# A change to a kernel

A Trainium2 kernel in raw Bass. Each change is traced through the code before it is run; then its result is given, and at the end why.

## The inputs

From the reference program:

~~~python
D_MODEL = 2048
BATCH = 1
SEQ = 512
DEPTH = 1
DEC_BATCH = 8
DEC_SEQ = 4
PAST_LEN = 4096
PAGE_SIZE = 128
N_META = 16
H_A = 4
DH_A = 128
D_A = H_A * DH_A
H_IDX = 16
D_IDX = 64
TOPK_MAX = 256
N_BUCKETS = 32
MAX_DIST = 128
Q_BLOCK = 128
H_B = 12
P_B = 64
D_B = H_B * P_B
N_B = 128
G_B = 2
CONV_W = 4
CONV_B = D_B + 2 * G_B * N_B
H_C = 6
DK_C = 128
DV_C = 128
D_C = H_C * DV_C
CONV_C = 2 * H_C * DK_C + H_C * DV_C
D_MIX = D_A + D_B + D_C
D_FF = 4 * D_MODEL
CHUNK = 64
EPS = 1e-6
ATTN_SCALE = DH_A ** -0.5
IDX_SCALE = (H_IDX * D_IDX) ** -0.5
SPLIT_SIZES = (D_A, D_A, D_A, H_IDX * D_IDX, D_IDX, H_IDX, D_B, CONV_B, H_B, CONV_C, D_C, H_C, H_C)
N_IN = sum(SPLIT_SIZES)
kernel_name = "hybrid_dsa_ssd_gdn_decode_step"
~~~

The reference program's inputs, by name, type and shape:

~~~text
x_prompt: float32 [1, 512, 2048]
x_sample: float32 [8, 4, 2048]
cache_k: float32 [1, 320, 128, 4, 128]
cache_v: float32 [1, 320, 128, 4, 128]
cache_kidx: float32 [1, 320, 128, 64]
page_table: int32 [8, 32]
state_ssm_conv: float32 [1, 8, 3, 1280]
state_ssm: float32 [1, 8, 12, 64, 128]
state_gdn_conv: float32 [1, 8, 3, 2304]
state_gdn: float32 [1, 8, 6, 128, 128]
meta_tokens: float32 [16, 2048]
rel_bias: float32 [32, 4]
norm_mix: float32 [1, 2048]
w_in: float32 [1, 2048, 7784]
q_norm: float32 [1, 128]
k_norm: float32 [1, 128]
ssm_conv_w: float32 [1, 4, 1280]
ssm_conv_b: float32 [1, 1280]
ssm_dt_bias: float32 [1, 12]
ssm_A_log: float32 [1, 12]
ssm_D: float32 [1, 12]
ssm_norm: float32 [1, 768]
gdn_conv_w: float32 [1, 4, 2304]
gdn_dt_bias: float32 [1, 6]
gdn_A_log: float32 [1, 6]
gdn_norm: float32 [1, 128]
w_out: float32 [1, 2048, 2048]
norm_mlp: float32 [1, 2048]
w_up: float32 [1, 2048, 8192]
w_down: float32 [1, 8192, 2048]
~~~

## The kernel

This version passes the check below. Parts that the changes do not touch are left out, as marked.

~~~python
from collections import namedtuple
from contextlib import ExitStack
import numpy as np
import concourse.bass as bass
from concourse import mybir
F32 = mybir.dt.float32
U32 = mybir.dt.uint32
I32 = mybir.dt.int32
ALU = mybir.AluOpType
ACT = mybir.ActivationFunctionType
AX = mybir.AxisListType
AP = bass.AP
P = 128
D = 2048
KT = D // P
SEQ, META = 512, 16
TP = SEQ + META
DB, DT = 8, 4
TS = DB * DT
TOK = TP + TS
HALF = TOK // 2
NT = [128, 128, 128, 128, TOK - 512]
TAIL = NT[4]
TAILP = TP - 512
HA, DH = 4, 128
DA = HA * DH
HI, DI = 16, 64
HB, PB, NB = 12, 64, 128
# ... lines 29 to 35 left out
TOPP, TOPS = 128, 256
# ... lines 37 to 39 left out
NEG = -1e30
TAKEN = -3e38
# ... lines 42 to 82 left out
CHUNK_W = 2048
# ... lines 84 to 86 left out
def constants():
    r = np.arange(P)
    block = np.where(r < TAILP, 0, 1 + (r - TAILP) // DT)
# ... lines 90 to 104 left out
    return {
# ... lines 106 to 112 left out
        "c_causal": np.where(r[:, None] >= r[None, :], 0.0, NEG).astype(f),
# ... lines 114 to 116 left out
def tile_rows(i):
# ... lines 118 to 121 left out
    return [(0, TAILP, "x_prompt", SEQ - TAILP), (TAILP, TS, "x_sample", 0)]
# ... lines 123 to 229 left out
def project_in(nc, dram, sb, plan, tag, banks, side=None, front=None):
# ... lines 231 to 233 left out
    with ExitStack() as ctx:
        sem = lambda n: ctx.enter_context(nc.semaphore(f"{tag}_{n}"))
        stage = ctx.enter_context(nc.sbuf_tensor(f"{tag}_stage", [P, 4, CH], F32))
        ps = [ctx.enter_context(nc.psum_tensor(f"{tag}_ps{n}", [P, CH], F32)) for n in range(banks)]
# ... lines 238 to 290 left out
        def _(pe):
            if front:
                front.tensor(pe)
            for n, ld in enumerate(loads):
# ... lines 295 to 301 left out
                if ld.kind == "F":
                    for k in range(KT):
                        wait_for_split(k)
                        for a, x in ((0, 0), (0, 1), (1, 0)):
                            for y in range(2):
# ... lines 307 to 309 left out
                                ins = pe.matmul(ps[(b + y) % banks][:, 0:HALF], piece(a, k), f32r(h[:, x, k, two_halves(y)]),
                                                start=first, stop=last)
                                if last:
                                    ins.then_inc(product, 1)
                        if side and k == KT // 2 - 1:
                            side.tensor(pe, 2 * n)
                else:
                    for m in range(5):
                        tok = slice(P * m, P * (m + 1)) if m < 4 else slice(TOK - P, TOK)
                        for k in range(4):
# ... lines 320 to 323 left out
                            for a, x in ((0, 0), (1, 0), (0, 1)):
# ... lines 325 to 327 left out
                                ins = pe.matmul(ps[(b + m) % banks][:, 0:w], f32r(h[:, x, ld.k0 + k, tok]), piece(a, k),
                                                start=first, stop=last)
                        if ld.step == 3:
                            ins.then_inc(product, 1)
                        elif m == 4:
                            ins.then_inc(stepped, 1)
# ... lines 334 to 421 left out
class Chain:
    def __init__(self, eng, sem):
        self.eng, self.sem, self.n = eng, sem, 0
    def __call__(self, ins):
        self.n += 1
        ins.then_inc(self.sem, 1)
# ... lines 428 to 433 left out
YW = XW - 3
def convolve(nc, dram, sb):
    with ExitStack() as ctx:
        sem = lambda n: ctx.enter_context(nc.semaphore(n))
        sbuf = lambda n, s: ctx.enter_context(nc.sbuf_tensor(n, s, F32))
        R = 4
# ... lines 440 to 454 left out
        nth = {f: n for n, f in enumerate(turned_f)}
        before = lambda f: sum(g < f for g in turned_f)
# ... lines 457 to 475 left out
        def _(pool):
# ... lines 477 to 481 left out
            for f in range(NCONV):
                x, own = xp[:, f % R], xp[:, f % R, RAW:XW].rearrange("p (b c) -> p b c", c=7)
                new = x[:, 3 + TP:RAW].rearrange("p (b c) -> p b c", c=DT)
# ... lines 485 to 489 left out
                pool.tensor_copy(last3[:, f % R, 0:3], x[:, TP:TP + 3])
# ... lines 491 to 493 left out
        def _(act):
            def silu(f):
# ... lines 496 to 500 left out
                act.activation(dest(f)[:, 0:TP], y[:, f % 2, 0:TP], ACT.Silu)
                own = y[:, f % 2, RAW:RAW + DB * 7 - 3]
                src = AP(tensor=own.tensor, offset=own.offset, ap=[list(own.ap[0]), [7, DB], [1, DT]])
                act.activation(dest(f)[:, TP:TOK].rearrange("p (b t) -> p b t", t=DT), src, ACT.Silu
                               ).then_inc(act_ready, 1)
            def small_copy(f):
                act.wait_ge(turned, nth[f] + 1)
                act.activation(sb["tm"][0:TAIL, 4, nth[f] * P:(nth[f] + 1) * P], small[nth[f] % 2][0:TAIL, :], ACT.Copy
                               ).then_inc(small_out, 1)
            act.wait_ge(par_in, 32)
            for f in range(NCONV + 2):
# ... lines 512 to 519 left out
                if f >= 2 and f - 2 in nth:
                    small_copy(f - 2)
        @block.vector
        def _(dve):
            step = Chain(dve, chain)
            def big_copy(f):
                n = nth[f]
# ... lines 527 to 533 left out
            for f in range(NCONV + 2):
                if f < NCONV:
                    dve.wait_ge(first, f + 1)
                    for i in range(1, 4):
                        ins = dve.scalar_tensor_tensor(out=y[:, f % 2, :], in0=xp[:, f % R, i:i + YW],
                                                       scalar=par[:, f, i:i + 1], in1=y[:, f % 2, :],
                                                       op0=ALU.mult, op1=ALU.add)
                        if i < 3:
                            step(ins)
                    ins.then_inc(conv, 1)
                if f >= 2 and f - 2 in nth:
# ... lines 545 to 548 left out
        def _(pe):
            ident = sb["ident"]
            def turn(f):
                n = nth[f]
# ... lines 553 to 559 left out
            for f in range(NCONV + 1):
# ... lines 561 to 565 left out
                if f >= 1 and f - 1 in nth:
# ... lines 567 to 569 left out
def gates(nc, dram, consts, sb):
    with ExitStack() as ctx:
# ... lines 572 to 578 left out
        ps = ctx.enter_context(nc.psum_tensor("g_ps", [P, 5, 36], F32))
# ... lines 580 to 604 left out
        def _(dve):
# ... lines 606 to 634 left out
            for b in range(9):
                ins = dve.tensor_scalar(by_block[0:TAIL, b, :], g[0:TAIL, 4, :], sb["members"][0:TAIL, b:b + 1], None,
                                        ALU.mult)
            ins.then_inc(g_ready, 1)
# ... lines 639 to 685 left out
def in_turns(order, *streams):
    for who in order:
# ... lines 688 to 1099 left out
def scans_tail(nc, dram, sb):
    with ExitStack() as ctx:
# ... lines 1102 to 1148 left out
        def _(pool):
# ... lines 1150 to 1154 left out
            for k in range(2):
                own = c_own[:, k, 1, TAILP:TAILP + DT]
                pool.tensor_copy(c_own[:, k, 0, 0:TAILP], bcT[:, 2 + k, 512:TP])
                pool.tensor_copy(AP(tensor=own.tensor, offset=own.offset, ap=[list(own.ap[0]), [TAIL + DT, DB], [1, DT]]),
                                 bcT[:, 2 + k, TP:TOK].rearrange("p (b t) -> p b t", b=DB)).then_inc(s["c_ready"], 1)
# ... lines 1160 to 1170 left out
            for z in range(2):
                part = slice(PB * z, PB * (z + 1))
                src = sb["el"][part, 5:13, 0:12].rearrange("p b (q r) -> p q b r", r=2)[:, :, :, z]
                pool.tensor_copy(el_nat[part, :, :], src).then_inc(s["el_ready"], 1)
# ... lines 1175 to 1183 left out
        def _(pe):
            ident = sb["ident"]
            def ssd():
# ... lines 1187 to 1219 left out
                for k in range(2):
                    last = pe.matmul(flat(e_ps[2 + k])[:, 0:384], tm[0:TAILP, 4, T_B + P * k:T_B + P * (k + 1)],
                                     xdtw[0:TAILP, 384 * k:384 * (k + 1)], start=True, stop=True)
# ... lines 1223 to 1238 left out
            def delta():
                pe.wait_ge(d["loaded"], 128)
                for h in range(HC):
                    out = flat(a_ps[h // 3])[:, 96 * (h % 3):96 * (h % 3 + 1)].rearrange("p (x t) -> p x t", x=2)
                    pe.matmul(out[:, :, 0:TAILP], st[:, h, :], kbq[:, h, :, 0:TAILP], start=True, stop=True)
                    for b in range(DB):
                        c = TAILP + DT * b
# ... lines 1246 to 1263 left out
                for h in range(HC):
                    last = pe.matmul(c_ps[h // 4][:, h % 4, :], wk[0:TAILP, h, :], u[0:TAILP, h, :], start=True, stop=True)
# ... lines 1266 to 1408 left out
def gate_and_norm(nc, dram, consts, sb):
    with ExitStack() as ctx:
# ... lines 1411 to 1414 left out
        ps = [ctx.enter_context(nc.psum_tensor(f"gn_ps{n}", [P, 4, P], F32)) for n in range(4)]
# ... lines 1416 to 1480 left out
                                   ).then_inc(s["norm_c_done"], 1)
        @block.vector
        def _(dve):
            step = Chain(dve, s["chain"])
            dve.wait_ge(s["par_in"], 32)
            dve.memset(ss[:, :, :], 1.0).then_inc(s["cleared"], 1)
            for i in range(5):
                n = NT[i]
                dve.wait_ge(s["silu"], i + 1)
                dve.tensor_tensor(yb[0:n, i, :], yb[0:n, i, :], z[0:n, i, 0:DBm], ALU.mult).then_inc(s["gated"], 1)
            dve.wait_ge(s["cleared"], 1)
            for i in range(5):
                n = NT[i]
                dve.wait_ge(s["sq_c"], i + 1)
                dve.tensor_reduce(ss[0:n, i, 2:8], sq[0:n, :].rearrange("p (h e) -> p h e", h=HC), AX.X, ALU.add
                                  ).then_inc(s["ss_c"], 1)
            dve.wait_ge(s["root"], 2)
            step(dve.reciprocal(ss[:, :, :], ss[:, :, :]))
            dve.wait_ge(s["norm_c_done"], 5)
            for i in range(6):
                if i < 5:
                    n = NT[i]
                    for k in range(2):
                        part = slice(384 * k, 384 * (k + 1))
                        dve.scalar_tensor_tensor(out=yb[0:n, i, part], in0=yb[0:n, i, part], scalar=ss[0:n, i, k:k + 1],
                                                 in1=norm_b[0:n, part], op0=ALU.mult, op1=ALU.mult)
                    y3 = yc[0:n, i, :].rearrange("p (h e) -> p h e", h=HC)
                    step(dve.tensor_tensor(y3, y3, bc(ss[0:n, i, 2:8].unsqueeze(2), [n, HC, DK]), ALU.mult))
                    dve.tensor_tensor(yc[0:n, i, :], yc[0:n, i, :], z[0:n, i, DBm:], ALU.mult).then_inc(s["normed"], 1)
                if i:
                    for g in range(3):
                        c = 3 * (i - 1) + g
                        m = NT[i - 1]
                        dve.wait_ge(s["turned"], c + 1)
                        if c == 0:
                            dve.wait_ge(skewed, 16 * HA)
                        dve.tensor_copy(mix[:, 4 * g:4 * g + 4, P * (i - 1):P * (i - 1) + m], ps[c % 4][:, :, 0:m]
                                        ).then_inc(s["out"], 1)
        @block.tensor
        def _(pe):
            pe.wait_ge(bias_in, 32)
            for x in range(8):
                if x >= 2:
                    pe.wait_ge(row_out, x - 1)
                pe.matmul(row_ps[x % 2][:, :], bc(rb[:, x // 2:x // 2 + 1], [32, P]),
                          onehot[:, 384 * (x % 2):384 * (x % 2 + 1)], start=True, stop=True).then_inc(row, 1)
            for i in range(5):
                n = NT[i]
                pe.wait_ge(s["normed"], i + 1)
                for g in range(3):
                    c = 3 * i + g
                    if c >= 4:
                        pe.wait_ge(s["out"], c - 3)
                    for x in range(4):
                        f = 4 * g + x
                        src = (yb if f < 6 else yc)[0:n, i, P * (f % 6):P * (f % 6 + 1)]
                        last = pe.transpose(ps[c % 4][:, x, 0:n], src, sb["ident"][0:n, 0:n])
                    last.then_inc(s["turned"], 1)
KB = 12
UNITS = D // P
TM = TOK - META
UW = KB * P
HM = (TOK - META) // 2
def kept_half(h):
    return slice(h * HM, (h + 1) * HM)
def in_time(*streams):
    due = [next(stream, None) for stream in streams]
# ... lines 1548 to 1563 stand in the diff
        sbuf = lambda n, s: ctx.enter_context(nc.sbuf_tensor(f"ao_{n}", s, F32))
        psum = lambda n: ctx.enter_context(nc.psum_tensor(f"ao_{n}", [P, CH], F32))
        qT, kT, kiT, qiT = sbuf("qT", [P, HA, TOK]), sbuf("kT", [P, HA, TOK]), sbuf("kiT", [P, TOK]), sbuf("qiT", [P, 8, TOK])
        v_tok, wi, toe, causal = sbuf("v_tok", [P, 5, DA]), sbuf("wi", [P, 5, HI]), sbuf("toe", [P, HA, 640]), sbuf("causal", [P, P])
        qn, kn, ss, ki2 = sbuf("qn", [P, DH]), sbuf("kn", [P, DH]), sbuf("ss", [P, 5, 8]), sbuf("ki2", [P, 5, 2, DI])
        qi4, wq, sel, selw = sbuf("qi4", [P, P]), sbuf("wq", [P, 2]), sbuf("sel", [P, META]), sbuf("selw", [P, 2, META])
        big = sbuf("big", [P, 5 * 2 * DA])
        qk = big[:, :].rearrange("p (i c) -> p i c", i=5)
        relu, sq = sbuf("relu", [P, 2, TP]), sbuf("sq", [P, 8, DH])
        at, part = [0], {}
        for name, n in (("bm", 2 * TP), ("lg", 2 * TP), ("outT", HA * TP)):
            part[name] = big[:, at[0]:at[0] + n]
            at[0] += n
        bm, lg = (part[n].rearrange("p (x t) -> p x t", x=2) for n in ("bm", "lg"))
        outT = part["outT"].rearrange("p (h t) -> p h t", h=HA)
        sc, best = sbuf("sc", [P, 3, TP]), sbuf("best", [P, 2, 8])
        mx, den, pT = sbuf("mx", [P, 2]), sbuf("den", [P, 2]), sbuf("pT", [P, 2, 512])
        mh, tile = sbuf("mh", [P, 2, KB, TM]), sbuf("tile", [P, 2, TM])
        ring, raw, mask = sbuf("ring", [P, 2, 2, UW]), sbuf("raw", [P, PARTS, UW // PARTS]), sbuf("mask", [P, PARTS, UW // PARTS])
        xin = sbuf("xin", [P, 4, TM])
        s_ps, t_ps, o_bank = [psum("s0"), psum("s1")], psum("t"), psum("o")
        o_ps = o_bank[:, :].rearrange("p (h d) -> p h d", h=HA)
        w_ps = [psum(f"w{n}") for n in range(4)]
        names = ("par_in", "ki_in", "v_in", "qi_in", "toe_in", "wq_in", "sq_ready", "summed", "root", "chain", "normed",
                 "turned", "out", "ki_out", "ki_turned", "saved", "copied", "w_scaled", "qi4_ready",
                 "relu_out", "acc", "mask_ready", "bm_ready", "lg_ready", "lg_out", "exp_ready", "p_ready", "p_turned",
                 "pT_out", "pv", "o_out", "score", "sums_out", "mix_saved",
                 "masked", "h_hi", "lo_even", "lo_odd", "product", "added")
        s = {n: sem(n) for n in names}
        qk_in = [sem(f"qk_in{i}") for i in range(5)]
        mix_in = [sem(f"mix_in{q}") for q in range(3)]
        x_in, x_out = ([sem(f"{n}{q}") for q in range(4)] for n in ("x_in", "x_out"))
        raw_in, masked_w, hi_ready, split = ([sem(f"{n}{q}") for q in range(PARTS)]
                                             for n in ("raw_in", "masked_w", "hi_ready", "split"))
        bits, f32r = (lambda ap: ap.bitcast(U32)), (lambda ap: ap.bitcast(F32R))
        rows, keys = [P, P, P, P, TAILP], [P * (i + 1) for i in range(4)] + [TP]
        blocks = lambda i: [(P * b, min(P, keys[i] - P * b)) for b in range(i + 1)]
        relus = lambda i, h: HI * (i - 1) + h
# ... lines 1602 to 1610 stand in the diff
        user = []
        for step in order:
            first_use[step[1:]] = use
            user += [step[1:]] * spans[step[1:]]
            use += spans[step[1:]]
        nth = {step[1:]: n for n, step in enumerate(order)}
        def freed(eng, use):
            if use < 2:
                return
            kind, i, h = user[use - 2]
            if kind == "i":
                eng.wait_ge(s["relu_out"], relus(i, h) + 1)
            elif kind == "w":
                eng.wait_ge(s["relu_out"], relus(4, 0) + 2 * h + 2)
            elif kind == "s":
                eng.wait_ge(s["sums_out"], 1)
            else:
                eng.wait_ge(s["lg_out"], HA * i + h + 1)
        bank = lambda step: s_ps[first_use[step] % 2]
        both = lambda step: [(s_ps[(first_use[step] + x) % 2], part) for x, part in wide]
        def lo_done(eng, k):
            if k % 2:
                eng.wait_ge(s["lo_odd"], k // 2 + 1)
            else:
                eng.wait_ge(s["lo_even"], k // 2 + 1)
        def slot_free(eng, n):
            if n >= 2:
                eng.wait_ge(s["product"], 2 * (n - 1))
        block = ctx.enter_context(nc.Block())
        @block.sync
        def _(sp):
            new = dram["projN"]
            flat = lambda name: (dram[name].rearrange("a b t h d -> (a b t) (h d)") if len(dram[name].shape) == 5
                                 else dram[name].rearrange("a b t d -> (a b t) d"))
            w_rows = dram["w_out"][0, DA:, :].rearrange("(q k p) n -> q p k n", q=PARTS, p=P)
            mix_t = dram["mixT"].rearrange("p (k t) -> p k t", k=KT)
            x_t = dram["xT"].rearrange("p (k t) -> p k t", k=KT)
            def weights():
                for n in range(UNITS):
                    yield unit_at(n - 2) + 4 if n > 1 else 0.0
                    for q in range(PARTS):
                        if n:
                            sp.wait_ge(split[q], n)
                        sp.dma_start(raw[:, q, :].rearrange("p (k w) -> p k w", k=KB // PARTS),
                                     w_rows[q][:, :, P * n:P * (n + 1)]).then_inc(raw_in[q], 16)
                    if n == 0:
                        first_inputs()
            def first_inputs():
                for q in range(3):
                    sp.dma_start(mh[:, 0, 4 * q:4 * q + 4, :], mix_t[:, 4 + 4 * q:8 + 4 * q, META:]).then_inc(mix_in[q], 16)
                sp.dma_start(qn[:, :], dram["q_norm"][0].partition_broadcast(P)).then_inc(s["par_in"], 16)
                sp.dma_start(kn[:, :], dram["k_norm"][0].partition_broadcast(P)).then_inc(s["par_in"], 16)
                sp.dma_start(causal[:, :], consts["c_causal"]).then_inc(s["par_in"], 16)
                sp.dma_start(sel[:, :], consts["c_sel"]).then_inc(s["par_in"], 16)
                for i in range(5):
                    tok = slice(P * i, P * i + NT[i])
                    sp.dma_start(qk[0:NT[i], i, :], new[tok, 0:2 * DA]).then_inc(qk_in[i], 16)
                for i in range(5):
                    tok = slice(P * i, P * i + NT[i])
                    for x in range(2):
                        sp.dma_start(ki2[0:NT[i], i, x, :], new[tok, N_KI:N_KI + DI]).then_inc(s["ki_in"], 16)
                    sp.dma_start(wi[0:NT[i], i, :], new[tok, N_WI:N_WI + HI]).then_inc(s["ki_in"], 16)
                for hh in range(8):
                    sp.dma_start(wq[META * hh:META * (hh + 1), :], new[512:TP, N_WI + 2 * hh:N_WI + 2 * hh + 2]
                                 ).then_inc(s["wq_in"], 16)
                sp.dma_start(qiT[:, :, :], dram["projT"][0:HI * DI, :].rearrange("(k p) t -> p k t", p=P)
                             ).then_inc(s["qi_in"], 16)
            def inputs():
# ... lines 1679 to 1687 left out
                for i in range(5):
                    yield 22.0 + 2.6 * i
                    sp.wait_ge(s["normed"], i + 1)
                    n = NT[i] if i < 4 else TAILP
                    sp.dma_start(kp[P * i:P * i + n, :], qk[0:n, i, DA:]).then_inc(s["saved"], 16)
                sp.dma_start(ks, qk[TAILP:TAIL, 4, DA:]).then_inc(s["saved"], 16)
                yield 90.0
                for dst, tok, c, n in (("v_prompt", slice(0, TP), N_V, DA), ("v_sample", slice(TP, TOK), N_V, DA),
                                       ("kidx_prompt", slice(0, TP), N_KI, DI), ("kidx_sample", slice(TP, TOK), N_KI, DI)):
# ... lines 1697 to 1710 left out
            for h in range(HA):
                sp.dma_start(dram["mixT"][:, TOK * h:TOK * h + TP], outT[:, h, :]).then_inc(s["mix_saved"], 16)
# ... lines 1713 to 1717 left out
        def _(pe):
            def weights():
                for n in range(UNITS):
                    for k in range(KB):
# ... lines 1722 to 1727 left out
                        for a, b in ((0, 0), (0, 1), (1, 0)):
                            w = f32r(ring[:, n % 2, a, P * k:P * (k + 1)])
                            for half in range(2):
# ... lines 1731 to 1733 left out
                                ins = pe.matmul(w_ps[2 * (n % 2) + half][:, 0:HM], w, f32r(mh[:, b, k, kept_half(half)]),
                                                start=first, stop=last)
                                if last:
                                    ins.then_inc(s["product"], 1)
# ... lines 1738 to 1757 left out
            def scores():
                for due, kind, i, h in order:
# ... lines 1760 to 1765 left out
                    if step == order[0][1:]:
# ... lines 1767 to 1769 left out
                    if kind == "i":
                        last = pe.matmul(bank(step)[:, 0:keys[i]], qiT[half, h // 2, q], kiT[half, 0:keys[i]],
                                         start=True, stop=True)
                    elif kind == "w":
                        pe.wait_ge(s["qi4_ready"], 1)
                        for ps, part in both(step):
                            last = pe.matmul(ps[:, 0:WIDE], qi4[half, :], kiT[half, part], start=True, stop=True)
                    elif kind == "s":
                        pe.wait_ge(s["relu_out"], relus(4, 0) + 4)
                        for ps, part in both(step):
                            for p in range(2):
                                last = pe.matmul(ps[0:n, 0:WIDE], selw[:, p, :], relu[:, p, part], start=(p == 0), stop=(p == 1))
                    elif i < 4:
                        pe.wait_ge(s["out"], 2 * i + 2)
                        last = pe.matmul(bank(step)[:, 0:keys[i]], qT[:, h, q], kT[:, h, 0:keys[i]], start=True, stop=True)
                    else:
                        pe.wait_ge(s["out"], 10)
                        for ps, part in both(step):
                            last = pe.matmul(ps[0:n, 0:WIDE], qT[:, h, q], kT[:, h, part], start=True, stop=True)
                    last.then_inc(s["score"], 1)
            def turns_of_weights():
                for c in range(5 * HA):
                    i, h = c // HA, c % HA
                    n = rows[i]
                    yield weights_at(i, h) + 1.0
# ... lines 1795 to 1803 left out
            def values():
                for c in range(5 * HA):
                    i, h = c // HA, c % HA
                    n = rows[i]
                    yield weights_at(i, h) + 3.5
# ... lines 1809 to 1819 left out
        def _(act):
# ... lines 1821 to 1833 left out
            def inputs():
# ... lines 1835 to 1848 left out
                act.activation(qi4[:, :].rearrange("p (k t) -> p k t", k=8), qiT[:, :, 512:TP], ACT.Copy
                               ).then_inc(s["qi4_ready"], 1)
            def positive():
                for due, kind, i, h in order:
                    step = (kind, i, h)
                    if kind == "i":
                        yield due + 1.2
                        act.wait_ge(s["score"], nth[step] + 1)
                        if relus(i, h) >= 2:
                            act.wait_ge(s["acc"], relus(i, h) - 1)
                        act.activation(relu[:, h % 2, 0:keys[i]], bank(step)[:, 0:keys[i]], ACT.Relu).then_inc(s["relu_out"], 1)
                    if kind == "w":
                        yield due + 1.5
                        act.wait_ge(s["score"], nth[step] + 1)
                        act.wait_ge(s["acc"], relus(4, 0) - 1 + h)
                        for ps, part in both(step):
                            act.activation(relu[:, h, part], ps[:, 0:WIDE], ACT.Relu).then_inc(s["relu_out"], 1)
            def exps():
                for c in range(5 * HA):
                    i, h = c // HA, c % HA
                    n, one = rows[i], lg[0:rows[i], c % 2, 0:keys[i]]
                    yield logits_at(i, h) + 1.2
# ... lines 1871 to 1873 left out
            def turned_out():
                for c in range(5 * HA):
                    i, h = c // HA, c % HA
                    n = rows[i]
                    yield weights_at(i, h) + 2.0
# ... lines 1879 to 1887 left out
        def _(pool):
# ... lines 1889 to 1902 left out
            def biased():
                for c in range(5 * HA):
                    i, h = c // HA, c % HA
                    n, L = rows[i], keys[i]
                    yield logits_at(i, h) - 3.5
                    pool.wait_ge(s["mask_ready"], i + 1)
# ... lines 1909 to 1914 left out
                    pool.tensor_tensor(bm[0:n, c % 2, 0:L], toe[0:n, h, 512 - P * i:512 - P * i + L], sc[0:n, i % 3, 0:L],
                                       ALU.add).then_inc(s["bm_ready"], 1)
            in_time(tiles(), lows(), biased())
        @block.vector
        def _(dve):
# ... lines 1920 to 1948 left out
            def inputs():
# ... lines 1950 to 1958 left out
                    dve.tensor_reduce(ss[0:NT[i], i, :], sq[0:NT[i], :, :], AX.X, ALU.add).then_inc(s["summed"], 1)
                yield 17.5
                dve.wait_ge(s["ki_turned"], 1)
                dve.tensor_copy(kiT[:, 0:512], s_ps[0][:, :])
                dve.tensor_copy(kiT[:, 512:TOK], s_ps[1][:, 0:TAIL]).then_inc(s["ki_out"], 1)
                dve.wait_ge(s["ki_in"], 16 * 15)
                for i in range(5):
                    step(dve.tensor_scalar(wi[0:NT[i], i, :], wi[0:NT[i], i, :], float(HI * DI) ** -0.5, None, ALU.mult))
                dve.wait_ge(s["wq_in"], 16 * 8)
                for p in range(2):
                    dve.tensor_scalar(selw[:, p, :], sel[:, :], wq[:, p:p + 1], float(HI * DI) ** -0.5, ALU.mult, ALU.mult
                                      ).then_inc(s["w_scaled"], 1)
                dve.wait_ge(s["root"], 1)
                step(dve.reciprocal(ss[:, :, :], ss[:, :, :]))
                for i in range(6):
                    yield 19.0 + 2.6 * i
                    if i < 5:
                        n = NT[i]
                        qk3 = qk[0:n, i, :].rearrange("p (h e) -> p h e", h=8)
                        step(dve.tensor_tensor(qk3, qk3, bc(ss[0:n, i, :].unsqueeze(2), [n, 8, DH]), ALU.mult))
                        dve.tensor_tensor(qk3[:, 0:4, :], qk3[:, 0:4, :], bc(qn[0:n, :].unsqueeze(1), [n, 4, DH]), ALU.mult)
                        dve.tensor_tensor(qk3[:, 4:8, :], qk3[:, 4:8, :], bc(kn[0:n, :].unsqueeze(1), [n, 4, DH]), ALU.mult
                                          ).then_inc(s["normed"], 1)
                    if i:
                        n, tok = NT[i - 1], slice(P * (i - 1), P * (i - 1) + NT[i - 1])
                        for x, (dst, src) in enumerate(((qT, t_ps), (kT, o_bank))):
                            dve.wait_ge(s["turned"], 2 * (i - 1) + x + 1)
                            dve.tensor_copy(dst[:, :, tok], src[:, :].rearrange("p (h t) -> p h t", h=HA)[:, :, 0:n]
                                            ).then_inc(s["out"], 1)
            def add_head(i, h):
                x = sc[:, i % 3, 0:keys[i]]
                dve.wait_ge(s["relu_out"], relus(i, h) + 1)
                if h == 0:
                    if i >= 3:
                        dve.wait_ge(s["bm_ready"], HA * (i - 2))
                    ins = dve.tensor_scalar(x, relu[:, 0, 0:keys[i]], wi[:, i, 0:1], None, ALU.mult)
                else:
                    ins = dve.scalar_tensor_tensor(out=x, in0=relu[:, h % 2, 0:keys[i]], scalar=wi[:, i, h:h + 1],
                                                   in1=x, op0=ALU.mult, op1=ALU.add)
                ins.then_inc(s["acc"], 1)
                dve.wait_ge(s["acc"], relus(i, h) + 1)
                if h == HI - 1:
                    step(dve.tensor_tensor(x[:, P * i:], x[:, P * i:], causal[:, :], ALU.add))
            def logits(i, h):
                c, n, L = HA * i + h, rows[i], keys[i]
                one = lg[0:n, c % 2, 0:L]
                dve.wait_ge(s["bm_ready"], c + 1)
                dve.wait_ge(s["score"], nth["h", i, h] + 1)
                if c >= 2:
                    dve.wait_ge(s["p_turned"], c - 1)
                if i < 4:
                    dve.tensor_tensor(one, bank(("h", i, h))[0:n, 0:L], bm[0:n, c % 2, 0:L], ALU.add).then_inc(s["lg_out"], 1)
                else:
                    (ps0, part0), (ps1, part1) = both(("h", i, h))
                    dve.tensor_tensor(lg[0:n, c % 2, part0], ps0[0:n, 0:WIDE], bm[0:n, c % 2, part0], ALU.add)
                    dve.tensor_tensor(lg[0:n, c % 2, part1], ps1[0:n, 0:WIDE], bm[0:n, c % 2, part1], ALU.add
                                      ).then_inc(s["lg_out"], 1)
                dve.wait_ge(s["lg_out"], c + 1)
                dve.tensor_reduce(mx[0:n, c % 2:c % 2 + 1], one, AX.X, ALU.max, negate=True).then_inc(s["lg_ready"], 1)
            def normalise(i, h):
                c, n = HA * i + h, rows[i]
                one = lg[0:n, c % 2, 0:keys[i]]
                dve.wait_ge(s["exp_ready"], c + 1)
                step(dve.reciprocal(den[0:n, c % 2:c % 2 + 1], den[0:n, c % 2:c % 2 + 1]))
                dve.tensor_scalar(one, one, den[0:n, c % 2:c % 2 + 1], None, ALU.mult).then_inc(s["p_ready"], 1)
            def heads_out(i):
# ... lines 2025 to 2079 stand in the diff
def clear_semaphores(nc, sb):
    with nc.Block() as block:
        @block.gpsimd
        def _(pool):
            pool.sem_clear(range(sb["const_in"].num, bass.NUM_HW_SEMAPHORES))
NROW = TS * HA
NSEL = TOPS + DT
SEG = PAST // 2
RING = 8
WINS = 8
VALUES = 6
SHARE = 105
DVE_LOWS = 19
AT_SPREAD, AT_PLACES, AT_LOGITS, AT_SOFTMAX, AT_WEIGHTS, AT_VALUES, AT_OUT = 8, 7, 37, 36, 39, 40, 54
def rows_of(segment):
    return slice(TS * segment, TS * (segment + 1))
def sample_constants():
    r = np.arange(NROW)
    tok, h = r // HA, r % HA
    b, t = tok // DT, tok % DT
    own = (h[:, None, None] == np.arange(HA)[None, :, None]) & (b[:, None, None] == np.arange(TS)[None, None, :] // DT)
    rows = np.concatenate([(np.arange(P) % 32)[:, None], (PAST + t)[:, None], h[:, None] == np.arange(HA),
                           b[:, None] == np.arange(DB), own.reshape(NROW, NROW)], axis=1)
    j = np.arange(TS)
    toks = np.concatenate([j[:, None] == tok[None, :], np.where(np.arange(DT)[None, :] > j[:, None] % DT, NEG, 0.0),
                           np.broadcast_to(PAST + np.arange(DT), (TS, DT))], axis=1)
    return {"c_rows": rows.astype(np.float32), "c_toks": np.concatenate([toks, toks], axis=0).astype(np.float32)}
R_MOD, R_QPOS, R_HEAD, R_BATCH, R_OWN = 0, 1, 2, 2 + HA, 2 + HA + DB
T_REP, T_CAUSAL, T_NEWPOS = 0, NROW, NROW + DT
def sample_scores(nc, dram, consts, sb):
    with ExitStack() as ctx:
        sem = lambda n: ctx.enter_context(nc.semaphore(f"ss_{n}"))
        sbuf = lambda n, s, t=F32: ctx.enter_context(nc.sbuf_tensor(f"ss_{n}", s, t))
        psum = lambda n, s: ctx.enter_context(nc.psum_tensor(f"ss_{n}", s, F32))
        GR, NG = 4, PAST // 512
        pt_i, ptf, offs = sbuf("pt_i", [P, DB * NG], I32), sbuf("ptf", [P, DB * NG]), sbuf("offs", [P, DB * NG], U32)
        raw, laid = sbuf("raw", [P, GR, 2, 4 * DI]), sbuf("laid", [P, 2, 4, 2, DI])
        qs, qbd = sbuf("qs", [P, HI, TS]), sbuf("qbd", [P, 4, 2, HI, DT])
        kn, wi = sbuf("kn", [DT, DB, DI]), sbuf("wi", [TS, HI])
        wt, w = sbuf("wt", [TS, DB, HI, DT]), sbuf("w", [P, 4, 2, TS])
        kiT, knT, relu = sbuf("kiT", [P, 2, 512]), sbuf("knT", [P, 4, DT]), sbuf("relu", [P, 2, 512])
        t_ps, s_ps = [psum(f"t{n}", [P, 4, P]) for n in range(2)], [psum(f"s{n}", [P, 512]) for n in range(2)]
        c_ps = [psum(f"c{n}", [2 * TS, 512]) for n in range(2)]
        names = ("par_in", "q_in", "chain", "offs_ready", "laid", "q_ready", "w_turned", "w_ready", "turned", "kiT_ready",
                 "scored", "relu_ready", "summed", "sc_out", "kn_turned")
        s = {n: sem(n) for n in names}
        keys_in = sb["gathered"][RING:]
        sc = sb["ssc"]
        units = [(g, p) for g in range(NG) for p in range(4)]
        block = ctx.enter_context(nc.Block())
        @block.sync
        def _(sp):
            for q in range(4):
                sp.dma_start(pt_i[32 * q:32 * (q + 1), :], dram["pages_q"][q].partition_broadcast(32)
                             ).then_inc(s["par_in"], 16)
            sp.dma_start(sb["c_rows"][:, :], consts["c_rows"]).then_inc(s["par_in"], 16)
            sp.dma_start(sb["c_toks"][:, :], consts["c_toks"]).then_inc(s["par_in"], 16)
            for x in range(2):
                src = dram["projT"][0:HI * DI, TP:TOK].rearrange("(h d) t -> d h t", d=DI)
                sp.dma_start(qs[64 * x:64 * (x + 1), :, :], src).then_inc(s["q_in"], 16)
            sp.dma_start(kn[:, :, :], dram["projN"][TP:TOK, N_KI:N_KI + DI].rearrange("(b s) d -> s b d", s=DT)
                         ).then_inc(s["q_in"], 16)
            sp.dma_start(wi[:, :], dram["projN"][TP:TOK, N_WI:N_WI + HI]).then_inc(s["q_in"], 16)
        @block.gpsimd
        def _(pool):
            pool.wait_ge(s["offs_ready"], 1)
            table = dram["cache_kidx"][0].rearrange("n (r x) d -> (n r) (x d)", x=4)
# ... lines 2147 to 2155 left out
        def _(dve):
# ... lines 2157 to 2169 left out
            step(dve.tensor_scalar(wi[:, :], wi[:, :], float(HI * DI) ** -0.5, None, ALU.mult))
            eye = sb["ident"][0:TS, 0:TS].rearrange("p (b t) -> p b t", b=DB).unsqueeze(2)
            step(dve.tensor_copy(wt[:, :, :, :], bc(eye, [TS, DB, HI, DT])))
            for b in range(DB):
                last = dve.tensor_tensor(wt[:, b], wt[:, b], bc(wi[:, :].unsqueeze(2), [TS, HI, DT]), ALU.mult)
# ... lines 2175 to 2181 left out
            def scores_out(g):
                dve.wait_ge(s["summed"], 4 * g + 4)
                seg, at = rows_of(g // 4), 512 * (g % 4)
                dve.tensor_copy(sc[seg, at:at + 512], c_ps[g % 2][seg, :]).then_inc(s["sc_out"], 1)
# ... lines 2186 to 2196 left out
            dve.memset(sc[rows_of(0), SEG:], TAKEN)
            dve.tensor_tensor(sc[seg, SEG:], c_ps[0][seg, 0:DT], sb["c_toks"][seg, T_CAUSAL:T_CAUSAL + DT], ALU.add
# ... lines 2199 to 2219 left out
        def _(pe):
# ... lines 2221 to 2238 left out
            def score(n, p):
# ... lines 2240 to 2251 left out
            for n, (g, p) in enumerate(units):
                if n + 1 < len(units):
                    turn(n + 1)
                score(n, p)
# ... lines 2256 to 2269 left out
def sample_inputs(nc, dram, sb):
    with ExitStack() as ctx:
# ... lines 2272 to 2274 left out
        ps = ctx.enter_context(nc.psum_tensor("si_ps", [P, 8, TS], F32))
# ... lines 2276 to 2279 left out
        def _(sp):
            sp.dma_start(qkv[:, :], dram["projN"][TP:TOK, 0:3 * DA]).then_inc(s["in"], 16)
# ... lines 2282 to 2288 left out
            sp.dma_start(sb["best_b"][:, :], sb["best"][upper, :]).then_inc(s["saved"], 16)
# ... lines 2290 to 2325 left out
class Choose:
# ... lines 2327 to 2331 left out
    def vector(self, dve):
        step = Chain(dve, self.chain)
        sc, best, idx = self.sb["ssc"], self.sb["best"], self.sb["idx"]
        for r in range(TOPS // 8):
            now = slice(8 * r, 8 * r + 8)
            step(dve.max(best[:, now], sc[:, :]))
            yield 22
            step(dve.max_index(idx[:, now], best[:, now], sc[:, :]))
            yield 22
            step(dve.match_replace(sc[:, :], best[:, now], sc[:, :], TAKEN))
# ... lines 2342 to 2352 left out
class AttendSample:
# ... lines 2354 to 2391 left out
    def gpsimd(self, pool):
# ... lines 2393 to 2408 left out
        for h in range(HA):
            pool.dma_start(self.dram["mixT"][:, TOK * h + TP:TOK * (h + 1)], self.oT[:, h, :]).then_inc(
# ... lines 2411 to 2418 left out
    def vector(self, dve):
# ... lines 2420 to 2423 left out
        step = Chain(dve, s["chain"])
# ... lines 2425 to 2435 left out
        step(dve.tensor_tensor(hit[:, :], sb["best"][first, :], backwards(sb["best_b"][:, :]), ALU.is_ge))
# ... lines 2437 to 2448 left out
        step(dve.tensor_scalar(dead[:, 0:TOPS], pos[:, 0:TOPS], float(PAST), NEG, ALU.is_ge, ALU.mult))
# ... lines 2450 to 2452 left out
        dve.tensor_scalar(dead[:, TOPS:], self.alive[:, :], 0.5, NEG, ALU.is_lt, ALU.mult).then_inc(s["pos_ready"], 1)
# ... lines 2454 to 2497 left out
        for h in range(1, HA):
            ins = dve.scalar_tensor_tensor(out=o[:, :], in0=self.o_ps[:, DH * h:DH * (h + 1)], scalar=col(R_HEAD + h),
                                           in1=o[:, :], op0=ALU.mult, op1=ALU.add)
            if h < HA - 1:
                step(ins)
            else:
                ins.then_inc(s["o_ready"], 1)
# ... lines 2505 to 2565 left out
KA = DA // P
WIDE = CHUNK_W // KA
NCH = D // WIDE
def output_and_mlp(nc, dram, sb):
    with ExitStack() as ctx:
# ... lines 2571 to 2574 left out
        ps = [ctx.enter_context(nc.psum_tensor(f"om_ps{n}", [P, CH], F32)) for n in range(BANKS)]
# ... lines 2576 to 2608 left out
        def _(sp):
# ... lines 2610 to 2619 left out
            load(0, lambda q: out[q][:, :, 0:WIDE])
# ... lines 2621 to 2624 left out
            for c in range(1, NCH):
                load(c, lambda q: out[q][:, :, WIDE * c:WIDE * (c + 1)])
# ... lines 2627 to 2656 left out
        def _(pe):
            def chunk(n, s, src, kt, bank_a, before, wait=None):
                cols = CHUNK_W // kt
                for m in range(cols // P):
                    for k in range(kt):
# ... lines 2662 to 2665 left out
                        for a, b in ((0, 0), (0, 1), (1, 0)):
                            w = f32r(ring[:, s, a, cols * k + P * m:cols * k + P * (m + 1)])
                            for half in range(2):
# ... lines 2669 to 2672 left out
                                ins = pe.matmul(ps[bank][:, 0:HM], w, f32r(src[:, b, k, kept_half(half)]),
                                                start=first, stop=last)
                                if last:
                                    ins.then_inc(product[bank], 1)
# ... lines 2677 to 2690 left out
            for t in range(KT):
                n, m = t // NCH, t % NCH
                for k in range(KA):
# ... lines 2694 to 2697 left out
                    for a, b in ((0, 0), (0, 1), (1, 0)):
                        w = f32r(ring[:, n % 2, a, WIDE * k + P * m:WIDE * k + P * (m + 1)])
                        for half in range(2):
# ... lines 2701 to 2703 left out
                            ins = pe.matmul(ps[bank][:, 0:HM], w, f32r(h[:, b, place(k), kept_half(half)]),
                                            start=first, stop=last)
                            if last:
                                ins.then_inc(product[bank], 1)
# ... lines 2708 to 2871 left out
def build(nc, dram, consts):
    with ExitStack() as ctx:
# ... lines 2874 to 2892 left out
        with ExitStack() as projection:
# ... lines 2894 to 2899 left out
            for name, shape in (("ssc", [2 * TS, SEG + DT]), ("c_rows", [P, R_OWN + NROW]), ("c_toks", [2 * TS, T_NEWPOS + DT]),
                                ("s_qkv", [TS, 3 * DA]), ("s_qT", [P, NROW]), ("s_kT", [P, NROW]), ("relh", [P, 32]),
                                ("best", [2 * TS, TOPS]), ("best_b", [TS, TOPS])):
# ... lines 2903 to 2937 left out
_OUTS = [
    ("y_prompt", (1, SEQ, D)), ("y_sample", (DB, DT, D)),
    ("k_prompt", (1, 1, TP, HA, DH)), ("v_prompt", (1, 1, TP, HA, DH)), ("kidx_prompt", (1, 1, TP, DI)),
# ... lines 2941 to 2984 left out
~~~

## The check

Each version is built for the chip and then run in the instruction-level simulator with its race detector on. The run must end, and the outputs must be finite and agree with the reference within bounds. A version can fail by a data race, a semaphore race, a deadlock, NaN or inf, wrong values, a read of memory that it has not written, or a refusal by the build. The simulator fills memory that was never written with NaN and refuses most reads of bytes that still belong to an earlier tile. The race detector takes semaphore waits and drains, with what follows from them, as order. Queue order serves between TensorE's matmuls and transposes, except in the row-tile case below; on another engine it does not order a compute instruction's write after an earlier compute instruction's read, whatever the distance. It also counts as data races, when nothing orders them, two engines on one PSUM bank and 32-partition quadrant, reads included; two matmuls from different row tiles of one tiling mode into one bank and quadrant; and two Pool instructions in which different Q7 cores both read or both write the same 16 partitions, the cores being counted from each operand's start partition. A wait on an engine's compute instruction covers its earlier compute instructions. Most reads of SBUF or PSUM bytes last written under another tensor's name are refused, padding included.

## Change 1, to the kernel above

~~~diff
--- before.py
+++ after.py
@@ -1548,16 +1548,21 @@
     while any(at is not None for at in due):
         who = min((at, n) for n, at in enumerate(due) if at is not None)[1]
         due[who] = next(streams[who], None)
-AS_FROM, AS_PER = (34.0, 46.0, 72.5, 111.0, 144.5, 178.0), (0.75, 1.65, 2.4, 2.1, 2.1, 3.0)
+SUM_PER, TOP_PER, HEAD_PER = (0, 0.5, 0.62, 0.75, 0), (0, 1.0, 1.25, 1.5, 1.5), (1.5, 1.6, 2.0, 2.4, 2.6)
 FIRST_UNIT, UNIT = 10.0, 11.4
-def when(phase, r):
-    return AS_FROM[phase] + AS_PER[phase] * r
+SUM_FROM, TOP_FROM, HEADS_FROM = {}, {}, {}
+CLOCK = 34.0
+for TILE in range(5):
+    SUM_FROM[TILE] = CLOCK
+    TOP_FROM[TILE] = SUM_FROM[TILE] + HI * SUM_PER[TILE] + 3 * (TILE == 4)
+    HEADS_FROM[TILE] = TOP_FROM[TILE] + (TOPP // 8 * TOP_PER[TILE])
+    CLOCK = HEADS_FROM[TILE] + 4 * HEAD_PER[TILE] + 3
 def unit_at(n):
     return FIRST_UNIT + UNIT * n
 def logits_at(i, h):
-    return when(0, 4 * h + 1.2) if i == 0 else when(i + 1, 4 * h + 1.7) if i < 4 else when(5, 1 + h)
+    return HEADS_FROM[i] + 2 + HEAD_PER[i] * h
 def weights_at(i, h):
-    return logits_at(i, h) + (1.5 if i == 0 else 2.8 if i == 4 else 2 * AS_PER[i + 1])
+    return logits_at(i, h) + HEAD_PER[i] + 0.5
 def attend_and_project(nc, dram, consts, sb):
     with ExitStack() as ctx:
         sem = lambda n: ctx.enter_context(nc.semaphore(f"ao_{n}"))
@@ -1602,9 +1607,8 @@
         half_of = lambda q: slice(UW // PARTS * q, UW // PARTS * (q + 1))
         WIDE = TP // 2
         wide = ((0, slice(0, WIDE)), (1, slice(WIDE, TP)))
-        order = [(when(0, h) - 2.5, "i", 1, h) for h in range(HI)]
-        order += [(when(i - 1, h) - 2.5, "i", i, h) for i in (2, 3) for h in range(HI)]
-        order += [(when(3, 5), "w", 4, 0), (when(3, 6.5), "w", 4, 1), (when(3, 9), "s", 4, 0)]
+        order = [(SUM_FROM[i] + SUM_PER[i] * h - 2.5, "i", i, h) for i in (1, 2, 3) for h in range(HI)]
+        order += [(SUM_FROM[4] - 1.5, "w", 4, 0), (SUM_FROM[4] - 0.5, "w", 4, 1), (SUM_FROM[4] + 1.8, "s", 4, 0)]
         order = sorted(order + [(logits_at(i, h) - 2.5, "h", i, h) for i in range(5) for h in range(HA)])
         spans = {step[1:]: (1 if step[1] == "i" or step[1] == "h" and step[2] < 4 else 2) for step in order}
         first_use, use = {}, 0
@@ -2025,55 +2029,44 @@
                 dve.wait_ge(s["pv"], HA * (i + 1))
                 dve.tensor_copy(outT[:, :, P * i:P * i + rows[i]], o_ps[:, :, 0:rows[i]]).then_inc(s["o_out"], 1)
             def attend():
-                yield when(0, -1)
-                dve.tensor_copy(sc[:, 0, 0:P], causal[:, :]).then_inc(s["mask_ready"], 1)
-                for h in range(HI):
-                    yield when(0, h)
-                    add_head(1, h)
-                    if h % 4 == 1:
-                        yield logits_at(0, h // 4)
-                        logits(0, h // 4)
-                    if h % 4 == 3:
-                        yield weights_at(0, h // 4)
-                        normalise(0, h // 4)
-                for i in range(1, 5):
+                for i in range(5):
                     n = rows[i]
                     x = sc[0:n, i % 3, 0:keys[i]]
-                    for r in range(TOPP // 8):
-                        yield when(i, r)
-                        step(dve.max(best[0:n, r % 2, :], x))
-                        step(dve.match_replace(x, best[0:n, r % 2, :], x, TAKEN))
-                        if i < 3:
-                            add_head(i + 1, r)
-                        if i == 3 and r == 10:
-                            dve.wait_ge(s["score"], nth["s", 4, 0] + 1)
-                            dve.wait_ge(s["bm_ready"], HA * 2)
-                            for ps, part in both(("s", 4, 0)):
-                                ins = dve.tensor_copy(sc[0:TAILP, 1, part], ps[0:TAILP, 0:WIDE])
-                            ins.then_inc(s["sums_out"], 1)
-                            dve.wait_ge(s["sums_out"], 1)
-                            step(dve.tensor_tensor(sc[0:TAILP, 1, 512:TP], sc[0:TAILP, 1, 512:TP], causal[0:TAILP, 0:TAILP],
-                                                   ALU.add))
-                        if r == 3 and i != 2:
-                            heads_out(0 if i == 1 else i - 2)
-                        if i >= 2 and r % 4 == 1:
-                            yield logits_at(i - 1, r // 4)
-                            logits(i - 1, r // 4)
-                        if i >= 2 and r % 4 == 3:
-                            yield weights_at(i - 1, r // 4)
-                            normalise(i - 1, r // 4)
-                    step(dve.tensor_scalar(x, x, TAKEN, NEG, ALU.not_equal, ALU.mult))
-                    diag = sc[0:n, i % 3, P * i:keys[i]]
-                    dve.tensor_tensor(diag, diag, causal[0:n, 0:n], ALU.add).then_inc(s["mask_ready"], 1)
-                yield logits_at(4, 0)
-                logits(4, 0)
-                heads_out(3)
-                for h in range(HA):
-                    if h + 1 < HA:
-                        yield logits_at(4, h + 1)
-                        logits(4, h + 1)
-                    yield weights_at(4, h)
-                    normalise(4, h)
+                    yield SUM_FROM[i] + 2.9 * (i == 4)
+                    if i == 0:
+                        dve.tensor_copy(sc[:, 0, 0:P], causal[:, :]).then_inc(s["mask_ready"], 1)
+                    if i == 4:
+                        dve.wait_ge(s["score"], nth["s", 4, 0] + 1)
+                        dve.wait_ge(s["bm_ready"], HA * 2)
+                        for ps, part in both(("s", 4, 0)):
+                            ins = dve.tensor_copy(sc[0:TAILP, 1, part], ps[0:TAILP, 0:WIDE])
+                        ins.then_inc(s["sums_out"], 1)
+                        dve.wait_ge(s["sums_out"], 1)
+                        step(dve.tensor_tensor(x[:, 512:], x[:, 512:], causal[0:TAILP, 0:TAILP], ALU.add))
+                    if i in (1, 2, 3):
+                        for h in range(HI):
+                            yield SUM_FROM[i] + SUM_PER[i] * h
+                            add_head(i, h)
+                            if h == 12:
+                                heads_out(i - 1)
+                    if i:
+                        for r in range(TOPP // 8):
+                            yield TOP_FROM[i] + TOP_PER[i] * r
+                            step(dve.max(best[0:n, r % 2, :], x))
+                            step(dve.match_replace(x, best[0:n, r % 2, :], x, TAKEN))
+                            if i == 4 and r == 2:
+                                heads_out(3)
+                        step(dve.tensor_scalar(x, x, TAKEN, NEG, ALU.not_equal, ALU.mult))
+                        diag = sc[0:n, i % 3, P * i:keys[i]]
+                        dve.tensor_tensor(diag, diag, causal[0:n, 0:n], ALU.add).then_inc(s["mask_ready"], 1)
+                    yield logits_at(i, 0)
+                    logits(i, 0)
+                    for h in range(HA):
+                        if h + 1 < HA:
+                            yield logits_at(i, h + 1)
+                            logits(i, h + 1)
+                        yield weights_at(i, h)
+                        normalise(i, h)
                 yield weights_at(4, 3) + 5.0
                 heads_out(4)
             in_time(masks(), inputs(), attend(), sums())
~~~

### Trace

1. Hunks in order. (a) `AS_FROM`/`AS_PER`/`when` go. Dictionaries `SUM_FROM`, `TOP_FROM`, `HEADS_FROM` replace them, and `logits_at`/`weights_at` are redefined; these are only due times that merge each engine's streams. (b) `order` gets new dues, which change the sequence of `s_ps` banks and `score` counts. (c) `attend()` on VectorE becomes strictly per tile: sums, top-k, mask, then four heads. It touches `sc`, `best`, `relu`, `lg`, `mx`, `den`, `outT`, and semaphores `acc`, `mask_ready`, `sums_out`, `lg_out`, `p_ready`, `o_out`.

2. Dues. `SUM_FROM` = 34, 43, 76.4, 117.32, 165.92. `TOP_FROM` = 34, 51, 86.32, 129.32, 168.92. `HEADS_FROM` = 34, 67, 106.32, 153.32, 192.92. `logits_at(0,h)` = 36, 37.5, 39, 40.5; `weights_at(0,h)` = 38, 39.5, 41, 42.5. With TOPP // 8 = 16 and TAILP = 16, names and shapes resolve.

3. PE order. h(0,*) falls at 33.5 to 38; i(1,*) 40.5 to 48; h(1,*) 66.5 to 71.3; i(2,*) 73.9 to 83.2; h(2,*) 105.82 to 111.82; i(3,*) 114.82 to 126.07; h(3,*) 152.82 to 160.02; w at 164.42 and 165.42; s at 167.72; h(4,*) from 192.42. VectorE consumes in the same tile order. `nth`, `first_use` and `user` are rebuilt from `order`, so banks and counts follow.

4. Does the changed first step lose a guard? It was ("i",1,0) and is now ("h",0,0). The guard reads `if step == order[0][1:]`, so it moves with the sort; its body is left out. h(0,0) additionally runs `pe.wait_ge(s["out"], 2 * i + 2)`. That count of 2 comes from VectorE after its `ki_out` copies out of `s_ps` in the same stream, and a wait on an engine's compute instruction covers its earlier compute instructions. The reuse of both banks is closed by that printed wait alone.

5. Bank reuse through `freed`. i(1,0) is use 4 and waits for h(0,2), `lg_out` 3. i(1,1) waits 4. i(1,2) waits `relu_out` 1. h(1,0) waits for relu (1,14). w(4,0) needs h(3,2) and h(3,3), so `lg_out` 15 and 16, due on VectorE by 162.52. s needs w(4,1), `relu_out` 48+2+2 = 52. h(4,0) needs `sums_out` 1, VectorE due 168.82. Each consumer precedes in its own queue.

6. `relu` slots. ScalarE waits `acc` at `relus - 1`, which names the add of two heads earlier in the same slot. For (2,0), relus 16, it waits 15, which is add 14 of slot 0. w waits 47 and 48, the last reads of slots 0 and 1. Adds are still issued in relus order 0 to 47, so the counts mean the same bytes.

7. `sc` slots. Tile 0 uses slot 0, copied from `causal`; tile 3 reuses it after `bm_ready` 4, the last read of tile 0. Tile 4 reuses slot 1 after `bm_ready` 8, the last read of tile 1. Tiles 1 and 2 are first users. Within a tile, the last add is waited through `acc`, and the causal add, max, replace and not_equal go through `step`. Tile 4 waits `sums_out` before the causal add on `x[:, 512:]`, a [16,16] operand against `causal[0:16, 0:16]`. The lines of `Chain` after its increment are left out, but its uses are of the existing form. No unordered access appears.

8. `lg`, `mx` and `den`. The sequence is L0, L1, N0, L2, N1, L3, N2, N3, then L4. L2 waits `p_turned` 1, whose producer needs N0, already issued. L3 waits 2 and needs N1, issued. L4 waits 3 and L5 waits 4; N2 and N3 precede. At the end L19 waits 18, with N17 issued before it. N(c-2) stands before L(c), so the exp writing `den` slot c%2 follows `lg_ready`, and the `p_turned` wait covers N(c-2)'s read. This closes.

9. Can static merging make a cycle? ScalarE positive(1,h) is due 41.7+0.5h and waits for add_head(1,h-2), due 42+0.5h, 0.3 later. PE score(1,h), due 40.5+0.5h, waits ScalarE at 40.7+0.5h. Take h = 4: PE 42.5, ScalarE 42.7 (relu 2, needs `acc` 1), VectorE add_head(1,0) at 43. Ahead of that on VectorE stands N(0,3) at 42.5, which needs exps(0,3) on ScalarE at 41.7, already past. It needs no PE turn beyond (0,1), due 40.5. The chain resolves.

10. A middle trip: turned_out(0,3) at 44.5 needs turns(0,3) on PE at 43.5. Before that, score(1,6) at 43.5 needs relu(1,4) at 43.7 and add_head(1,2) at 44, none behind the ScalarE item. heads_out(0), at add_head(1,12) due 49, needs values(0,3) at 46, whose ScalarE part is at 44.5. Tile 2 spacing is 0.62 and tile 3 is 0.75, both looser.

11. Last tile. w(4,1) on PE at 165.42 needs ScalarE at 165.92; before that stands turned_out(3,2) at 165.02, needing PE 164.02. turned_out(3,3) at 167.42 follows the second w relu at 166.92. heads_out(3) at 171.92 follows values(3,3) at 168.92. values(4,0) comes well after it, so `o_ps` is copied out in program time; the PE-side wait is left out.

12. Pool `biased(i,0)` is due `HEADS_FROM - 1.5`; the mask follows the last top-k round, due `HEADS_FROM - TOP_PER`. Backward gaps are 0.5 for tile 1, 0.25 for tile 2, 0 for tiles 3 and 4, and 1.5 for tile 0 (32.5 against 34). Could a weight item close a loop within 0.5? That needs a VectorE mask or sum item, due at or before the mask, to depend on a Pool item due after `biased`. The weight-stream dues on Pool and VectorE are left out, and no printed line gives such a pair.

13. `big` aliasing: `bm`, `lg` and `outT` overlay `qk`. The first `lg` write is still after `bm_ready` 1 and the first `outT` write is later still, after `pv` 4. VectorE's last `qk` write is due 29.4, before both. The guard in `biased` is left out and unaltered, and Pool still runs c = 0 first.

14. Weighing. Data order, counts and buffer reuse all close. The riskiest new access is the early reuse of `s_ps` by i(1,*) after the heads of tile 0, closed by `freed` with `lg_out`. A residual chance of deadlock remains in the merge of unseen weight streams. The forecast is that the run ends with correct outputs.

Verdict before the run: it passes the check (chance of passing: 82 in 100).

### Result

The version passed the check. It also gave the right result on a Trainium2 chip.

## Why change 1 passed

A near version deadlocked:

~~~text
DeadlockException: Deadlock detected!
simulate(): machine quiescent with 10 timeline(s) still parked — deadlock:
  Core 0: PE waits for DVE, DVE waits for PE.
  The program has branches, so an instruction said to be still to come may never run.
  Core 0: PE is stuck at I-16542 (EventSemaphore, just before kernel.py:1788): ao_sums_out (Sem157) is 0 and must be >= 1. DVE I-18298 (TensorCopy, kernel.py:2042) would add 1, but comes 29 instructions after I-18244, where DVE is stuck.
[cut]
~~~

From that version to this one:

~~~diff
--- before.py
+++ after.py
@@ -1555,5 +1555,5 @@
 for TILE in range(5):
     SUM_FROM[TILE] = CLOCK
-    TOP_FROM[TILE] = SUM_FROM[TILE] + HI * SUM_PER[TILE] + 2 * (TILE == 4)
+    TOP_FROM[TILE] = SUM_FROM[TILE] + HI * SUM_PER[TILE] + 3 * (TILE == 4)
     HEADS_FROM[TILE] = TOP_FROM[TILE] + (TOPP // 8 * TOP_PER[TILE])
     CLOCK = HEADS_FROM[TILE] + 4 * HEAD_PER[TILE] + 3
@@ -1609,5 +1609,5 @@
         wide = ((0, slice(0, WIDE)), (1, slice(WIDE, TP)))
         order = [(SUM_FROM[i] + SUM_PER[i] * h - 2.5, "i", i, h) for i in (1, 2, 3) for h in range(HI)]
-        order += [(HEADS_FROM[3] - 12, "w", 4, 0), (HEADS_FROM[3] - 10, "w", 4, 1), (HEADS_FROM[3] - 7, "s", 4, 0)]
+        order += [(SUM_FROM[4] - 1.5, "w", 4, 0), (SUM_FROM[4] - 0.5, "w", 4, 1), (SUM_FROM[4] + 1.8, "s", 4, 0)]
         order = sorted(order + [(logits_at(i, h) - 2.5, "h", i, h) for i in range(5) for h in range(HA)])
         spans = {step[1:]: (1 if step[1] == "i" or step[1] == "h" and step[2] < 4 else 2) for step in order}
@@ -2033,5 +2033,5 @@
                     n = rows[i]
                     x = sc[0:n, i % 3, 0:keys[i]]
-                    yield SUM_FROM[i]
+                    yield SUM_FROM[i] + 2.9 * (i == 4)
                     if i == 0:
                         dve.tensor_copy(sc[:, 0, 0:P], causal[:, :]).then_inc(s["mask_ready"], 1)
~~~

The easiest place to break was the pair "s" (tile 4 sums) and "h" of tile 3 in `order`. TensorE and VectorE each run one static queue, and the bank step after "s" must pass `eng.wait_ge(s["sums_out"], 1)` in `freed`. The new `attend()` raises `sums_out` only in tile 4, after all four `logits(3, h)`, each of which waits for the "h" score of tile 3. So "s" must stand after every ("h", 3, h) on TensorE.

This version puts "s" at `SUM_FROM[4] + 1.8` = 167.72. The last ("h", 3, 3) is at 160.02 and ("h", 4, 0) at 192.42, whose VectorE consumer follows the `sums_out` copies.

The near version used `HEADS_FROM[3] - 7` = 146.32, before ("h", 3, 0) at 152.82. There `user[use - 2]` is "s", so TensorE waited for `sums_out`. The message confirms it: PE stuck at I-16542 with `ao_sums_out` 0, its TensorCopy I-18298 coming 29 instructions after I-18244, where DVE is stuck. That I-18244 is the score wait in `logits(3, 0)` is likely, since the line is cut. The rule, that a cycle of waits across in-order queues never ends, comes from the code and message. The near version's other two edits, 2 to 3 and 2.9, were not run apart.

The trace in hindsight. Steps 3 and 5 decided it: 3 places "s" at 167.72 after ("h", 3, 3) at 160.02, and 5 traces `sums_out` to VectorE at 168.82 before ("h", 4, 0). The recounted dues, bank uses and semaphore counts hold. Step 14 misplaces the risk: "The riskiest new access is the early reuse of `s_ps` by i(1,*)"; the near run broke at the step after "s", on `sums_out`, not on `lg_out`. Step 5's close, "Each consumer precedes in its own queue", gives no reason for the one pair that mattered. Steps 4, 7, 11, 12 and 13 leaned on left-out lines; the run settles their doubts, including the weight-stream merge of step 12, for this schedule only.

To carry over. When due times reorder a static queue that shares two banks, check that each step whose release comes late in the consumer's new program order, here "s" and `sums_out`, stands after every step that consumer needs first.
